# A change to a kernel

A Trainium2 kernel in Tile. Each change is traced through the code before it is run; then its result is given, and at the end why.

## The inputs

From the reference program:

~~~python
D_MODEL = 1024
BATCH = 1
SEQ = 512
DEPTH = 2
N_MIXERS = 3
GLA_HEADS = 4
GLA_DK = D_MODEL // 2 // GLA_HEADS
GLA_DV = D_MODEL // GLA_HEADS
GLA_RANK = 16
GLA_NORMALIZER = 16.0
GLA_CHUNK = 64
GLA_IN = 2 * GLA_HEADS * GLA_DK + 2 * GLA_HEADS * GLA_DV + GLA_RANK
GDN_HEADS = 8
GDN_DK = D_MODEL // GDN_HEADS
GDN_DV = D_MODEL // GDN_HEADS
GDN_CONV = 4
GDN_CHUNK = 64
GDN_CONV_CH = 2 * GDN_HEADS * GDN_DK + GDN_HEADS * GDN_DV
GDN_IN = GDN_CONV_CH + GDN_HEADS * GDN_DV + 2 * GDN_HEADS
SG_WIDTH = D_MODEL
SG_GROUPS = 8
SG_CHUNK = 128
D_FF = ((8 * D_MODEL // 3 + 127) // 128) * 128
FFN_CONV = 3
LN_EPS = 1e-5
RMS_EPS = 1e-6
ALPHA = (2 * DEPTH) ** 0.25
BETA = (8 * DEPTH) ** -0.25
N_GLA_LAYERS = len(range(0, DEPTH, N_MIXERS))
N_GDN_LAYERS = len(range(1, DEPTH, N_MIXERS))
N_SGU_LAYERS = len(range(2, DEPTH, N_MIXERS))
kernel_name = "hybrid_gla_gdn_sgu_convffn_deepnorm"
~~~

The reference program's inputs, by name, type and shape:

~~~text
x: float32 [1, 512, 1024]
gla_w_in: float32 [1, 1024, 3088]
gla_w_gk2: float32 [1, 16, 512]
gla_b_gk: float32 [1, 512]
gla_norm_w: float32 [1, 256]
gla_w_out: float32 [1, 1024, 1024]
gdn_w_in: float32 [1, 1024, 4112]
gdn_conv_w: float32 [1, 4, 3072]
gdn_a_log: float32 [1, 8]
gdn_dt_bias: float32 [1, 8]
gdn_norm_w: float32 [1, 128]
gdn_w_out: float32 [1, 1024, 1024]
sg_w_in: float32 [0, 1024, 2048]
sg_ln_g: float32 [0, 1024]
sg_ln_b: float32 [0, 1024]
sg_w_sp: float32 [0, 8, 128, 128]
sg_b_sp: float32 [0, 8, 128]
sg_w_out: float32 [0, 1024, 1024]
ffn_w_in: float32 [2, 1024, 5632]
ffn_conv_w: float32 [2, 3, 5632]
ffn_w_out: float32 [2, 2816, 1024]
ln_g: float32 [2, 2, 1024]
ln_b: float32 [2, 2, 1024]
~~~

## The kernel

This version passes the check below. Parts that the changes do not touch are left out, as marked.

~~~python
from contextlib import ExitStack
import concourse.bass as bass
import concourse.tile as tile
from concourse import mybir
from concourse.masks import make_identity
from concourse._compat import with_exitstack
F32 = mybir.dt.float32
F32R = mybir.dt.float32r
I32 = mybir.dt.int32
U8 = mybir.dt.uint8
AF = mybir.ActivationFunctionType
ALU = mybir.AluOpType
P = 128
D = 1024
S = 512
NTB = S // P
NC = D // P
DFF = 2816
NF = DFF // P
GH = 4
DH = 8
H0 = 32
ALPHA = 4.0 ** 0.25
FORMS = ("a11", "a22", "a12", "w1", "v2", "v3", "v4")
FOLD_ALL = {"b11": ("a11", 0), "t1": ("w1", 2), "t2": ("v2", 0), "b21": ("a12", 1), "t3": ("v3", 0), "b22": ("v4", 2),
            "t4": ("a22", 0)}
FOLD_NEW = {"b11": "b11", "t1": "b12", "t2": "b22", "b21": "b21", "t3": None, "b22": None, "t4": "b21"}
FOLD = [(n, FOLD_NEW[n], *FOLD_ALL[n]) for n in ("b11", "b21", "t1", "t2", "b22", "t3", "t4")]
LN_EPS = 1e-5
RMS_EPS = 1e-6
GLA_SCALE = 128.0 ** -0.5
GDN_SCALE = 128.0 ** -0.5
GROUPS = ((0, 8), (8, 16), (16, 22))
SLOTS = 45
FFN_SLOTS = 6
FOLDED = 6
AHEAD = 2
RAWB = 3
WB = 4
LOOKAHEAD = 2
TAIL = 4
HEADSTART = 4
INV_DELAY = 31.0
INV_APART = 3.2
CONV_DELAY = 6.0
COLS_DELAY = 64.0
SCORES_APART = 4.0
FIRST_CONVS = 2.0
BASE_PACE = 1.8
RESID_DELAY = 24.0
def c4(t):
    return t.rearrange("p (c i) -> p c i", c=4)
def blk(i, n=P):
    return slice(i * n, i * n + n)
class Trunk:
    def __init__(self, ctx, tc):
        self.tc = tc
        self.nc = nc = tc.nc
        self.n = 0
        ec = ctx.enter_context
        ap = ec(tc.tile_pool(name="acts", bufs=1))
        self.xh = ap.tile([P, NC, S], F32R, name="xh", tag="xh")
        self.xl = ap.tile([P, NC, S], F32R, name="xl", tag="xl")
        self.wp = ec(tc.tile_pool(name="wts", bufs=WB))
        self.hp = ec(tc.tile_pool(name="resid", bufs=2 * NTB))
        self.rp = ec(tc.tile_pool(name="raws", bufs=RAWB))
        self.cp = ec(tc.tile_pool(name="const", bufs=1))
        self.sp = ec(tc.tile_pool(name="small", bufs=4))
        self.pp = ec(tc.tile_pool(name="ps", bufs=8, space=bass.MemoryType.PSUM))
        self.dp = ec(tc.tile_pool(name="scratch", bufs=1, space=bass.MemoryType.DRAM))
        self.mp = None
        self.stage("gla", SLOTS)
        self.resets()
        self.ident = self.keep([P, P], "ident")
        make_identity(nc, self.ident)
        ones = self.keep([P, 32], "one")
        self.one, self.warm, self.eps = (ones[:, i:i + 1] for i in range(3))
        nc.gpsimd.memset(ones, 1.0)
        nc.gpsimd.memset(self.eps, LN_EPS)
        self.h = None
        self.plan = []
        self.issued = 0
        self.loaded = 0
        self.taken = 0
        self.held = 0
        self.look = 1
        self.pin = True
        self.ready = []
        self.dve = 0.0
        self.clk = 0.0
        self.tasks = []
        self.flags = {}
        self.tabled = None
        self.wide = None
        self.block = None
        self.next_block = 0.0
        self.late = []
        self.parts = []
        self.after = ()
        self.first = None
        self.between = None
    def uid(self, s):
        self.n += 1
        return f"{s}_{self.n}"
    def stage(self, name, slots):
        if self.mp is not None:
            self.mp.release()
        self.mp = self.tc.alloc_tile_pool(name=name, bufs=slots, reuse_waits="tile")
    def resets(self):
        self.reset = self.own([P, S], "reset")
        self.nc.vector.memset(self.reset, 1.0)
        self.nc.vector.memset(c4(self.reset)[:, :, 0:1], 0.0)
    def resid(self, s):
        return self.hp.tile([P, S], F32, name=self.uid(s), tag="h")
    def slot(self, s, dt=F32):
        return self.mp.tile([P, S], dt, name=self.uid(s), tag="slot")
    def room(self, s):
        return self.parts.pop(0) if self.parts else self.slot(s, F32R)
    def psum(self, s):
        return self.pp.tile([P, S], F32, name=self.uid(s), tag="bank")
    def small(self, shape, s, dt=F32, bufs=None):
        return self.sp.tile(shape, dt, name=self.uid(s), tag=s, bufs=bufs)
    def own(self, shape, s, dt=F32):
        return self.mp.tile(shape, dt, name=self.uid(s), tag=s, bufs=1)
    def keep(self, shape, s, dt=F32):
        return self.cp.tile(shape, dt, name=self.uid(s), tag=s)
    def spawn(self, gen, delay=0.0):
        self.tasks.append([self.clk + delay, gen])
    def set(self, name, delay=0.0):
        self.flags[name] = self.clk + delay
    def is_set(self, name):
        return name in self.flags and self.flags[name] <= self.clk
    def until(self, name):
        while not self.is_set(name):
            yield 0.4
    def pump(self):
        for t in list(self.tasks):
            if t[0] <= self.clk:
                try:
                    t[0] = self.clk + next(t[1])
                except StopIteration:
                    self.tasks.remove(t)
    def idle(self):
        self.clk = max(self.clk + 0.1, min(t[0] for t in self.tasks))
        self.pump()
    def wait(self, *names):
        while not all(self.is_set(x) for x in names):
            if not self.tasks:
                self.clk += 0.5
            else:
                self.idle()
    def drain(self):
        while self.tasks:
            self.idle()
    def mm(self, out, a, b, start=True, stop=True, joined=False):
        n = 1
        for d in b.shape[1:]:
            n *= d
        self.clk += n * (0.00045 if b.dtype == F32R else 0.00175)
        t = self.nc.tensor.matmul(out, a, b, start=start, stop=stop, skip_group_check=joined)
        if self.pin:
            self.tc.keep_in_program_order(t)
        if n == S:
            self.wide = t
        elif self.block is not None:
            self.behind(t, self.block)
            self.block = None
        return t
    def vec(self, cost, ready=0.0):
        self.dve = max(self.dve, self.clk + 0.2, ready) + cost
        return self.dve
    def tr(self, out, a, n=P):
        self.clk += 0.11
        t = self.nc.tensor.transpose(out, a, self.ident[:n, :n])
        if self.pin:
            self.tc.keep_in_program_order(t)
    def tr4(self, out, a):
        for j in range(4):
            self.tr(out[:, blk(j)], a[:, blk(j)])
    def mm4(self, out, a, b):
        for j in range(4):
            self.mm(out[:, blk(j)], a[:, blk(j)], b[:, blk(j)])
    def block_turn(self, apart):
        while self.clk < self.next_block:
            yield self.next_block - self.clk
        self.next_block = self.clk + apart
        self.block = self.wide
    def plan_fm(self, w, col):
        self.plan.append(("fm", w, col))
    def plan_tm(self, w, row, n, col, slots=False):
        self.plan.append(("tm", w, row, n, col, slots))
    def plan_rep(self, w, col):
        self.plan.append(("rep", w, col))
    def plan_pad(self, pieces):
        self.plan.append(("pad", pieces))
    def plan_out(self, w, row, n, tail=0):
        npair = (n + 1) // 2
        for hf in range(2):
            for cp in range(npair):
                self.plan_tm(w, row + 2 * cp * P, min(2, n - 2 * cp), hf * S, hf == 1 and cp >= npair - tail)
    def plan_fold(self, w, f0, f1):
        group = {"w": w, "f0": f0, "m": (f1 - f0) // 2}
        for name, quarter, _, _ in FOLD:
            for i in range(0, group["m"], 2):
                self.plan.append(("fold", group, name, quarter, i))
    @staticmethod
    def in_slots(item):
        return item[0] == "tm" and item[5]
    def issue(self, item):
# ... lines 210 to 216 left out
        raw = self.rp.tile([P, 1024], F32, name=self.uid("raw"), tag="raw")
        used = 1024
        if item[0] == "fm":
            _, w, col = item
            r3 = raw.rearrange("p (c f) -> p c f", c=NC)
            w3 = w[:, col:col + P].rearrange("(c p) f -> p c f", p=P)
            step = NC if self.issued else NC // 2
            for c in range(0, NC, step):
                (nc.sync if self.issued else nc.scalar).dma_start(r3[:, c:c + step, :], w3[:, c:c + step, :])
        else:
            _, w, row, n, col, _ = item
# ... lines 228 to 240 left out
        wh = self.wp.tile([P, 1024], F32R, name=self.uid("wh"), tag="wh")
        wl = self.wp.tile([P, 1024], F32R, name=self.uid("wl"), tag="wl")
# ... lines 243 to 254 left out
    def issue_rep(self, w, col):
        nc = self.nc
        raw = self.rp.tile([P, 1024], F32, name=self.uid("raw"), tag="raw")
        r3 = raw[:, :P].rearrange("p (c f) -> p c f", c=NC)
        nc.sync.dma_start(r3, w[:, col:col + 16].rearrange("(c p) f -> p c f", p=P))
        self.held += 1
        wt = self.wp.tile([P, 1024], F32R, name=self.uid("wh"), tag="wh").rearrange("p (c f) -> p c f", c=NC)
        w5 = wt[:, :, :96].rearrange("p c (r t f) -> p c r t f", r=3, t=2)
        src = r3.unsqueeze(2).to_broadcast([P, NC, 3, 16])
        self.opening(nc.scalar.copy(w5[:, :, :, 0, :], src),
                     nc.vector.tensor_sub(w5[:, :, :, 1, :], src, w5[:, :, :, 0, :]))
        return wt[:, :, :96]
    def issue_pad(self, pieces):
        nc = self.nc
        raw = self.rp.tile([P, 1024], F32, name=self.uid("raw"), tag="raw")
        r3 = raw[:, :S].rearrange("p (c f) -> p c f", c=NC)
        nc.gpsimd.memset(raw[:, :S], 0.0)
        for w, col, n, at in pieces:
            nc.sync.dma_start(r3[:, :, at:at + n], w[:, col:col + n].rearrange("(c p) f -> p c f", p=P))
        self.held += 1
        wt = self.wp.tile([P, 1024], F32R, name=self.uid("wh"), tag="wh").rearrange("p (c f) -> p c f", c=NC)
        self.split_out(wt[:, :, :64], wt[:, :, 64:], r3)
        self.vec(0.62)
        return wt
    def fold_load(self, group, quarter, i):
        w, m = group["w"], group["m"]
        n = min(2, m - i)
        if quarter == "b21":
            t = self.rp.tile([P, 1024], F32, name=self.uid("raw"), tag="raw")
        else:
            t = self.mp.tile([P, 1024], F32, name=self.uid(quarter), tag="folded", bufs=FOLDED)
        col = (int(quarter[2]) - 1) * S
        rows = w.rearrange("(c p) f -> p c f", p=P)
        c0 = group["f0"] + 2 * i + int(quarter[1]) - 1
        src = rows[:, c0:c0 + 2 * n - 1:2, col:col + S]
        self.nc.sync.dma_start(t[:, :n * S].rearrange("p (j f) -> p j f", j=n), src)
        group[quarter, i] = t
    def issue_fold(self, group, name, quarter, i):
        nc = self.nc
# ... lines 294 to 302 left out
        wh = self.wp.tile([P, 1024], F32R, name=self.uid("wh"), tag="wh")
        wl = self.wp.tile([P, 1024], F32R, name=self.uid("wl"), tag="wl")
# ... lines 305 to 307 left out
    def prefetch(self):
        while self.issued < min(len(self.plan), self.taken + self.look):
            self.load_ahead(self.issued + 1)
            item = self.plan[self.issued]
            if self.held == WB and not self.in_slots(item):
                break
            self.ready.append(self.issue(item))
            self.issued += 1
        self.load_ahead(self.taken + self.look + AHEAD)
    def load_ahead(self, until):
        self.loaded = max(self.loaded, self.issued)
        while self.loaded < min(len(self.plan), until) and self.plan[self.loaded][0] == "fold":
            _, group, _, quarter, i = self.plan[self.loaded]
            if quarter:
                self.fold_load(group, quarter, i)
            self.loaded += 1
    def weight(self):
        self.taken += 1
        self.prefetch()
        return self.ready.pop(0)
    def spend(self):
        self.held -= 1
        self.prefetch()
    def fm_mms(self, ps, w, lo, hi, late=False):
        o = ps[:, lo:hi]
        if not isinstance(w, list):
            m = w.shape[2]
            for c in range(NC):
                for i, x in enumerate((self.xh, self.xl)):
                    self.mm(ps[:m, lo:hi], w[:, c, :m], x[:, c, lo:hi], c + i == 0, c + i == NC)
                if c % 2:
                    self.pump()
            return
        if late:
# ... lines 342 to 344 left out
            else:
                order = (0, 0, xh), (0, 0, xl), (1, 0, xh), (1, 0, xl), (0, 1, xh), (1, 1, xh)
            for n, (i, part, x) in enumerate(order):
                for c in range(4):
                    self.mm(o, w[i][part][:, blk(c)], x[:, 4 * i + c, lo:hi], n + c == 0, n == 5 and c == 3)
                if n == 2 and self.between:
                    self.between()
# ... lines 352 to 355 left out
        for c in range(NC):
            xh, xl = self.xh[:, c, lo:hi], self.xl[:, c, lo:hi]
            wh, wl = (t[:, blk(c % 4)] for t in w[c // 4])
            self.mm(o, wh, xh, c == 0, False)
            self.mm(o, wh, xl, False, False)
            self.mm(o, wl, xh, False, c == NC - 1)
            if c % 2:
                self.pump()
    def fm_items(self, items):
        start = 0 if all(self.is_set(("x", tb)) for tb in range(NTB)) else HEADSTART
        first = items[:start]
        ws, banks = [], []
        for turn, half in enumerate((0, 1) if first else ()):
            self.wait(("x", 2 * half), ("x", 2 * half + 1))
            for i, f in enumerate(first):
                if not turn:
                    ws.append(self.weight())
                    banks.append(self.psum("fm"))
                self.fm_mms(banks[i], ws[i], half * 256, half * 256 + 256, self.pin and not turn and i < 2)
                if turn:
                    self.spend()
# ... lines 377 to 383 left out
    def tm_terms(self, ps, ah, al, wh, wl, first, last, joined=False):
        self.mm(ps, ah, wh, first, False, joined)
        self.mm(ps, ah, wl, False, False, joined)
        self.mm(ps, al, wh, False, last, joined)
    def tm_half(self, a, n, tail, done, slots=False, pieces=1):
        npair = (n + 1) // 2
        ps = [[self.psum("tm") for _ in range(pieces if tb == NTB - 1 else 1)] for tb in range(NTB)]
        def terms(tb, cp, w, piece=None):
            for i in range(len(ps[tb])) if piece is None else (piece,):
                cols = blk(i, S // len(ps[tb]))
                for j in range(min(2, n - 2 * cp)):
                    c = 2 * cp + j
                    self.tm_terms(ps[tb][i][:, cols], *a(c, tb), *(t[:, cols] for t in w[j]), c == 0, c == n - 1)
            self.pump()
# ... lines 398 to 414 left out
    def x_tm(self, done):
        a = lambda c, tb: (self.xh[:, c, blk(tb)], self.xl[:, c, blk(tb)])
        self.tm_half(a, NC, 1, done)
# ... lines 418 to 477 left out
    def exp_ln_table(self):
        load = self.nc.scalar.preload_act_table_set("natural_log_exp_and_others")
        self.tc.keep_in_program_order(load)
        self.table(load)
    def behind(self, ins, other):
        self.tc.add_manual_dep(
            ins.ins, other.ins.name,
            mybir.DependencyInfo(mybir.DependencyClass.NoSync, mybir.DependencyReason.DATA), reason="order")
    def table(self, ins):
        if self.tabled is not None:
            self.behind(ins, self.tabled)
        self.tabled = ins
    def split_out(self, dst_h, dst_l, src):
        return self.nc.scalar.copy(dst_h, src), self.nc.vector.tensor_sub(dst_l, src, dst_h)
    def opening(self, *parts):
        if self.first is not None:
            for ins, other in zip(parts, self.first):
                self.behind(ins, other)
        self.first = parts
    def rsqrt(self, y, x, n):
        nc = self.nc
        t = self.small([P, n], f"rs_t{n}", bufs=2)
        yi = y.bitcast(I32)
        nc.vector.tensor_single_scalar(yi, x.bitcast(I32), 1, op=ALU.logical_shift_right)
        nc.vector.tensor_scalar(yi, yi, -1.0, float(0x5F3759DF), op0=ALU.mult, op1=ALU.add)
        nc.vector.tensor_scalar_mul(x, x, -0.5)
        for _ in range(3):
            nc.vector.tensor_mul(t, y, x)
            nc.vector.tensor_mul(t, t, y)
            nc.vector.scalar_tensor_tensor(y, t, 1.5, y, ALU.add, ALU.mult)
    def columns(self, specs):
        loads = []
        for i, (rows, n, dst) in enumerate(specs):
            if i % 4 == 0:
                t = self.slot("rows")
# ... lines 513 to 516 left out
        ps, at = self.psum("cols"), 0
# ... lines 518 to 520 left out
        at = 0
        for _, n, dst in loads:
            self.nc.vector.tensor_copy(dst, ps[:, at:at + n])
            at += n
    def x_part(self, tb, hf):
        ps = self.psum("xT")
        self.tr4(ps, self.h[tb][hf])
        xs = (slice(None), slice(4 * hf, 4 * hf + 4), blk(tb))
        parts = self.split_out(self.xh[xs], self.xl[xs], c4(ps))
        if hf:
            self.set(("x", tb))
        return parts
    def load_x(self, x):
        nc = self.nc
        self.h = [[self.resid("h") for _ in range(2)] for _ in range(NTB)]
        def load(tb, hf):
            nc.sync.dma_start(self.h[tb][hf], x[blk(tb), blk(hf, S)])
            self.set(("h", tb, hf))
# ... lines 539 to 542 left out
        self.look = 0
        self.tc.keep_in_program_order(nc.scalar.copy(self.warm, self.one))
        ps = self.psum("warm")
        for _ in range(2):
# ... lines 547 to 559 left out
        def between():
            self.opening(*self.x_part(1, 1))
            self.look = 1
            self.prefetch()
            for tb in range(2, NTB):
                for hf in range(2):
                    load(tb, hf)
            self.look = LOOKAHEAD
        self.between = between
        def second():
            for tb in range(2, NTB):
                for hf in range(2):
                    self.last = self.x_part(tb, hf)
                yield 1.2
            for t, row in self.late:
                nc.gpsimd.tensor_copy(t[:, :1], self.xl[:, NC - 1, S - 1:].bitcast(F32))
                nc.gpsimd.dma_start(t, row.partition_broadcast(P))
        self.spawn(second(), 7.0)
    def ln_consts(self, g, b):
        self.lg, self.lb = self.keep([P, 4 * NC], "lg"), self.keep([P, 4 * NC], "lb")
        self.keep([P, 24], "pad")
        self.specs = [(w.rearrange("i j (c p) -> (i j c) p", p=P), 4 * NC, t)
                      for w, t in ((g, self.lg), (b, self.lb))]
    def ln_begin(self, li, g, b):
        self.li = li
        self.gb = None
        self.gb_rows = (g, b)
        for tb in range(NTB):
            self.flags.pop(("x", tb), None)
    def ln_gb(self, room=None):
        if self.gb is None:
            self.gb = []
            for src in self.gb_rows:
                for hf in range(2):
                    t = room.pop(0) if room else self.slot("gb")
                    self.nc.sync.dma_start(t, src[blk(hf, S)].partition_broadcast(P))
                    self.gb.append(t)
        return self.gb
    def sqrt_table(self):
        load = self.nc.scalar.preload_act_table_set("sqrt_and_others")
        self.tc.keep_in_program_order(load)
        self.table(load)
# ... lines 602 to 617 left out
    def ln(self, tb, spill=False):
# ... lines 619 to 629 left out
        for hf in range(2):
# ... lines 631 to 641 left out
            else:
                nc.scalar.copy(self.xh[xs], c4(xf))
            nc.vector.tensor_sub(self.xl[xs], c4(xf), self.xh[xs])
            ready = self.vec(0.7, self.clk + (2.6 if hf else 0.0))
# ... lines 646 to 664 left out
        def center(mv):
            for hf in range(2):
                nc.vector.scalar_tensor_tensor(h[hf], h[hf], mv[:, 0:1], gb[hf], ALU.subtract, ALU.mult)
# ... lines 668 to 688 left out
        def affine():
            for hf in range(2):
                for tb in range(NTB):
                    t = self.h[tb][hf]
                    nc.vector.tensor_mul(t, t, gb[hf])
                    nc.vector.tensor_add(t, t, gb[2 + hf])
                    self.set(("h", tb, hf))
                    yield 1.8
        self.spawn(affine(), 9.0)
    def ffn_plan(self, w_in, w_out):
        for f0, f1 in GROUPS:
            for f in range(f0, f1):
                self.plan_fm(w_in, f * P)
                self.plan_fm(w_in, DFF + f * P)
            if f1 < NF:
                self.plan_fold(w_out, f0, f1)
            else:
                for hf in range(2):
                    for f in range(f0, f1, 2):
                        self.plan_tm(w_out, f * P, min(2, f1 - f), hf * S, True)
    def ffn_consts(self, conv_w):
        cw = self.keep([P, 6 * NF], "ffn_cw" + str(len(self.specs)))
        rows = conv_w.rearrange("k (b p) -> (k b) p", p=P)
        n = 4 * NF
        self.specs += [(rows[:n], n, cw[:, :n]), (rows[n:], 2 * NF, cw[:, n:])]
        return cw
    def ffn_conv(self, ps, cw, b, a):
        nc = self.nc
        tap = lambda k: cw[:, k * 2 * NF + b:k * 2 * NF + b + 1]
        nc.scalar.activation(a, ps, AF.Identity, scale=tap(2))
        for d in (1, 2):
            nc.vector.scalar_tensor_tensor(a[:, d:], ps[:, :S - d], tap(2 - d), a[:, d:], ALU.mult, ALU.add)
        return a
    def ffn(self, cw, li, g, b, final, out=False):
        nc = self.nc
        self.stage(f"ffn{li}", FFN_SLOTS)
        fine = lambda: tuple(self.mp.tile([P, 1792], F32R, name=self.uid(n), tag=n, bufs=4) for n in ("fh", "fl"))
        for gi, (f0, f1) in enumerate(GROUPS):
            act, items, forms = {}, [], []
            last = gi == len(GROUPS) - 1
            if last:
                self.parts = [t[:, blk(i, S)] for _ in range(4) for t in fine() for i in range(3)]
                for _ in range(FOLDED):
                    t = self.mp.tile([P, 1024], F32, name=self.uid("b"), tag="folded", bufs=FOLDED)
                    self.parts += [t[:, blk(i, S)].bitcast(F32R) for i in range(2)]
            for f in range(f0, f1):
                def gate(ps, f=f):
                    a = self.ffn_conv(ps, cw, f, self.slot("conv"))
                    nc.scalar.activation(a, a, AF.Gelu)
                    act[f] = a
                def up(ps, f=f, f1=f1):
                    odd = (f - f0) % 2
                    if not odd:
                        t = self.mp.tile([P, 2048], F32, name=self.uid("form"), tag="form", bufs=2)
# ... lines 743 to 760 left out
                def plain(ps, f=f, f1=f1):
                    u = self.ffn_conv(ps, cw, NF + f, self.slot("conv"))
                    nc.vector.tensor_mul(u, u, act.pop(f))
                    t = self.room("gh"), self.room("gl")
                    self.split_out(*t, u)
                    forms.append(t)
                    if f == f1 - 3:
                        self.look = 5
                items += [gate, plain if last else up]
            self.fm_items(items)
            if last:
                self.drain()
                self.ln_begin(li, g, b)
                if out:
                    t = self.mp.tile([P, 2048], F32, name=self.uid("form"), tag="form", bufs=2)
# ... lines 776 to 781 left out
    def folded(self, forms, first):
# ... lines 783 to 787 left out
        def update(name, r, ps):
            low, high = (r, 0), (r, 1)
            top, right = (2 + r, 0), (2 + r, 1)
            at, op = {"b11": (top, ALU.add), "t1": (high, ALU.add), "t2": (right, ALU.subtract), "b21": (top, ALU.add),
                      "t3": (high, ALU.subtract), "b22": (right, ALU.add), "t4": (low, ALU.add)}[name]
            tb, hf = at
            h = self.h[tb][hf]
# ... lines 795 to 802 left out
        for name, _, form, at in FOLD:
# ... lines 804 to 820 left out
    def split_y(self, y, hf, sg):
        for tb in range(NTB):
            ps = self.psum("yT")
            self.tr4(ps, sg[tb][hf])
            y[tb][hf] = t = self.slot("yh", F32R), self.slot("yl", F32R)
            self.split_out(*t, ps)
            self.set(("y", tb, hf), 1.5)
    def gates(self, nw, width, sg):
        nc = self.nc
        r = S // width
        for hf in range(2):
            def done(tb, ps, hf=hf):
                t = self.slot("sg")
                nc.scalar.activation(t, ps, AF.Silu)
                t3 = t.rearrange("p (r d) -> p r d", r=r)
                nc.vector.tensor_mul(t3, t3, nw.unsqueeze(1).to_broadcast([P, r, width]))
                sg[tb][hf] = t
                self.set(("sg", tb, hf), 2.0)
            self.x_tm(done)
    def gla_plan(self, w_in, w_out):
        for hd in range(GH):
            self.plan_fm(w_in, hd * P)
            self.plan_fm(w_in, 512 + hd * P)
            if hd == 0:
                self.plan_rep(w_in, 3072)
        for base in (1024, 2048):
            for hf in range(2):
                for cp in range(NC // 2):
                    self.plan_tm(w_in, 2 * cp * P, 2, base + hf * S)
        self.plan_out(w_out, 0, NC, TAIL)
    def gla_consts(self, w_gk2, b_gk, norm_w):
        nc = self.nc
        self.gk2 = self.own([96, S], "gk2", F32R)
        def factor():
            raw = self.slot("gk")
            nc.gpsimd.tensor_copy(raw[:, :1], self.xl[:, NC - 1, 255:256].bitcast(F32))
            for i in range(6):
                nc.gpsimd.dma_start(raw[16 * i:16 * i + 16, :], w_gk2)
            yield 8.0
            yield from self.until(("x", NTB - 1))
            self.behind(nc.scalar.copy(self.gk2, raw[:96, :]), self.last[0])
            self.behind(nc.vector.tensor_sub(self.gk2[32:64, :], raw[32:64, :], self.gk2[32:64, :]), self.last[1])
        self.spawn(factor(), 3.0)
# ... lines 864 to 874 left out
    def gla(self, li, g, b):
# ... lines 876 to 880 left out
        for _ in range(GH):
# ... lines 882 to 884 left out
        def lr_done(ps):
            self.exp_ln_table()
            nc.scalar.copy(lr[:96, :], ps[:96, :])
            nc.vector.tensor_sub(lr[64:96, :], ps[64:96, :], lr[64:96, :])
            for hd in range(GH):
                self.spawn(prepare(hd), 4.0 + 6.0 * hd)
        def qk_done(ps, hd, which):
            t = self.slot("qk")
            if which == 0:
                nc.scalar.mul(t, ps, GLA_SCALE)
                q[hd] = t
            else:
                nc.scalar.copy(t, ps)
                k[hd] = t
                self.set(("qk", hd), 1.0)
        def prepare(hd):
            ps = self.psum("z")
            self.mm(ps, self.gk2[:, blk(hd)], lr[:96, :])
            z, na = self.slot("z"), self.slot("na")
            nc.scalar.activation(z, ps, AF.Identity, bias=self.b_gk[:, hd:hd + 1])
# ... lines 905 to 959 left out
        def turn(hd):
            pk = self.psum("kt")
            self.tr4(pk, prep[hd][3])
            kts[hd] = self.slot("kt")
            nc.scalar.copy(kts[hd], pk)
        def core(hd):
            yield from self.until(("prep", hd))
# ... lines 967 to 970 left out
            for ck in range(4):
                early, late = blk(2 * ck, 64), blk(2 * ck + 1, 64)
                self.mm(pa[:64, early], ke[:, early], qe[:, early])
                self.mm(pa[64:, late], ke[:, late], qe[:, late])
                self.mm(pa[:64, late], cx[:, early], cx[:, late])
            scr = sct[hd]
            for rows, cols in ((slice(0, 64), slice(0, P)), (slice(64, P), slice(64, P))):
# ... lines 978 to 985 left out
            yield 2.0
            vh, v0 = hd // 2, (hd % 2) * 256
            yield from self.until(("v", 3, vh))
            if hd > 0:
                yield from self.until(("outs", hd - 1))
            kt, kts[hd] = kts[hd], None
            vv = [v[ck][vh][:, v0:v0 + 256] for ck in range(4)]
            st, o[hd] = ([self.slot(s), self.slot(s)] for s in ("state", "o"))
            half = lambda t, ck: t[ck // 2][:, blk(ck % 2, 256)]
            pd = [self.psum("ds") for _ in range(2)]
            for ck in range(3):
                self.mm(half(pd, ck), kt[:, blk(ck)], vv[ck])
            for ck in range(3):
                if ck == 0:
                    nc.vector.tensor_copy(half(st, ck), half(pd, ck))
                else:
                    nc.vector.scalar_tensor_tensor(half(st, ck), half(st, ck - 1), dec[:, ck:ck + 1], half(pd, ck),
                                                   ALU.mult, ALU.add)
            yield 1.2
            self.set(("outs", hd))
            po = [self.psum("o") for _ in range(2)]
            for ck in range(4):
                self.mm(half(po, ck), scr[:, blk(ck)], vv[ck], True, ck == 0)
                if ck > 0:
                    self.mm(half(po, ck), qd[:, blk(ck)], half(st, ck - 1), False, True)
            for i in range(2):
                nc.scalar.copy(o[hd][i], po[i])
            for ck in range(4):
                nc.scalar.activation(half(po, ck), half(po, ck), AF.Square, accum_out=ss[:, hd, ck:ck + 1])
            yield 1.0
            prep[hd] = None
# ... lines 1017 to 1035 left out
        for hf in range(2):
            def v_done(tb, ps, hf=hf):
                v[tb][hf] = t = self.slot("v")
                nc.scalar.copy(t, ps)
                self.set(("v", tb, hf), 2.4)
            self.x_tm(v_done)
# ... lines 1042 to 1045 left out
    def mixer_out(self, y, li, g, b, final=None):
        self.ln_begin(li, g, b)
        def a(c, tb):
            hf = c // 4
            self.wait(("y", tb, hf))
            return tuple(t[:, blk(c % 4)] for t in y[tb][hf])
        self.out_proj(a, NC, True, self.ln)
    def gdn_plan(self, w_in, w_out):
        for hd in range(DH):
            if hd == HEADSTART:
                self.plan_pad([(w_in, 4096, 8, 0), (w_in, 4104, 8, H0)])
            self.plan_fm(w_in, 1024 + hd * P)
        for base in (2048, 0):
            for hd in range(DH):
                self.plan_fm(w_in, base + hd * P)
        for hf in range(2):
            for cp in range(NC // 2):
                self.plan_tm(w_in, 2 * cp * P, 2, 3072 + hf * S)
        self.plan_out(w_out, 0, NC, TAIL)
    def gdn_consts(self, conv_w, a_log, dt_bias, norm_w):
        nc = self.nc
        self.gdn_cw = self.keep([P, 96], "gdn_cw")
        self.specs.append((conv_w.rearrange("k (b p) -> (k b) p", p=P), 96, self.gdn_cw))
        self.gdn_nw = self.keep([P, P], "gdn_nw")
        self.late.append((self.gdn_nw, norm_w))
        self.gdn_al = self.keep([P, 2], "gdn_al")
        nc.gpsimd.dma_start(self.gdn_al[H0:H0 + 8, 0:1], a_log.unsqueeze(1))
        nc.gpsimd.dma_start(self.gdn_al[H0:H0 + 8, 1:2], dt_bias.unsqueeze(1))
    def gdn_conv(self, ps, b, a):
        nc = self.nc
        tap = lambda k: self.gdn_cw[:, k * 24 + b:k * 24 + b + 1]
        nc.scalar.activation(a, ps, AF.Identity, scale=tap(3))
        for d in (1, 2, 3):
            self.conv = nc.vector.scalar_tensor_tensor(a[:, d:], ps[:, :S - d], tap(3 - d), a[:, d:],
                                                       ALU.mult, ALU.add)
        self.table(nc.scalar.activation(a, a, AF.Silu))
        return a
    def gdn(self, li, g, b):
# ... lines 1084 to 1100 left out
        def ba_done(ps):
            self.exp_ln_table()
            z, na = self.slot("z"), self.slot("na")
            nc.scalar.copy(z[:64, :], ps[64:, :])
            nc.vector.tensor_add(z[:64, :], z[:64, :], ps[:64, :])
            self.table(nc.scalar.activation(ba[:8, :], z[:8, :], AF.Exp, scale=-1.0))
# ... lines 1107 to 1145 left out
        def squares(hd):
            for i in (hd, hd + 1):
                pt = self.psum("qT")
                self.tr4(pt, q[i])
                for ck in range(4):
                    nc.scalar.activation(pt[:, blk(ck)], pt[:, blk(ck)], AF.Square, accum_out=ssq[:, 0, i, ck:ck + 1])
                self.set(("ssq", 0, i))
        def k_done(ps, hd):
            k[hd] = self.gdn_conv(ps, 8 + hd, self.resid("conv"))
            if hd % 2:
                delay = CONV_DELAY + (FIRST_CONVS if hd < HEADSTART else 0.0)
                self.spawn(k_task(hd - 1), delay)
                self.spawn(k_task(hd), delay)
        def q_done(ps, hd):
            q[hd] = self.gdn_conv(ps, hd, self.slot("conv"))
            if hd % 2:
                self.spawn(q_task(hd - 1), CONV_DELAY)
        def k_task(hd):
            pg = self.psum("pg")
            self.mm4(pg, k[hd], k[hd])
            am[hd] = a = self.slot("am")
            nc.scalar.copy(a, pg)
            dg = self.slot("dg")
            nc.gpsimd.affine_select(c4(dg), c4(a), pattern=[[0, 4], [1, P]], compare_op=ALU.is_equal,
# ... lines 1170 to 1185 left out
                u = hd // 4 * 64 + qq * 16 + hd % 4 * 4
                (nc.gpsimd, nc.sync)[qq % 2].dma_start(self.dblk[u:u + 4].rearrange("c j i -> j c i"), c4(a)[r, :, r])
            self.set(("am", hd), 2.0)
        def q_task(hd):
            squares(hd)
            for i in (hd, hd + 1):
                yield from self.until(("am", i))
            for i in (hd, hd + 1):
                pq = self.psum("pq")
                self.mm4(pq, k[i], q[i])
                nc.vector.tensor_mul(pj[i], pj[i], pq)
                nc.gpsimd.affine_select(c4(pj[i]), c4(pj[i]), pattern=[[0, 4], [1, P]], compare_op=ALU.is_ge,
                                        fill=0.0, base=0, channel_multiplier=-1)
                self.set(("pj", i), 2.0)
        tt = self.mp.tile([P, 2 * S], F32, name=self.uid("tt"), tag="tt", bufs=1)
        m2 = self.mp.tile([P, 2 * S], F32, name=self.uid("m2"), tag="m2", bufs=1)
        t3 = tt.rearrange("p (i c) -> p i c", i=32)
        m3 = m2.rearrange("p (j i) -> p j i", j=32)
        nc.gpsimd.memset(tt, 0.0)
        nc.gpsimd.memset(tt[:, 0:1024:33], 1.0)
        def base():
            for hd in range(DH):
                yield from self.until(("am", hd))
            yield 2.0
            nc.sync.dma_start(m2, self.dblk.rearrange("u j i -> u (j i)"))
            yield 4.0
            tmp = self.mp.tile([P, 256], F32, name=self.uid("tmp"), tag="tmp", bufs=1)
            for j in range(31):
                n, m = 31 - j, j + 1
                tv = tmp[:, :n * m].rearrange("p (i c) -> p i c", i=n)
                nc.vector.tensor_tensor(tv, m3[:, j, j + 1:].unsqueeze(2).to_broadcast([P, n, m]),
                                        t3[:, j, :m].unsqueeze(1).to_broadcast([P, n, m]), ALU.mult)
                nc.vector.tensor_add(t3[:, j + 1:, :m], t3[:, j + 1:, :m], tv)
                if j % 3 == 2:
                    yield BASE_PACE
            nc.vector.tensor_copy(m2.rearrange("p (c i) -> p c i", c=32), t3.rearrange("p i c -> p c i"))
            nc.sync.dma_start(self.dinv.rearrange("u c i -> u (c i)"), m2)
            nc.sync.dma_start(self.dinvt.rearrange("u i c -> u (i c)"), tt)
            for pair in range(4):
                t = self.slot("T")
                t8 = t.rearrange("p (u i) -> p u i", u=8)
                nc.gpsimd.memset(t8[:32, :, 32:], 0.0)
                for hd in (2 * pair, 2 * pair + 1):
                    rm[hd] = self.slot("rm")
                    nc.gpsimd.memset(rm[hd], 0.0)
                for qq in range(4):
                    rw = blk(qq, 32)
                    u = pair // 2 * 64 + qq * 16 + pair % 2 * 8
                    if qq < 3:
                        nc.sync.dma_start(t8[rw, :, blk(qq % 2, 32)],
                                          self.dinvt[u:u + 8].rearrange("u i c -> i u c"))
                    for i in range(2):
                        (nc.sync, nc.gpsimd)[qq % 2].dma_start(
                            c4(rm[2 * pair + i])[rw, :, rw],
                            self.dinv[u + 4 * i:u + 4 * i + 4].rearrange("c j i -> j c i"))
                parts.append(t8)
                if pair == 0:
                    self.spawn(inverses(), INV_DELAY)
                yield 4.5
        parts = []
        def inverses():
            low, up = slice(0, 32), slice(32, 64)
            units = [(i, ck, 4 * i + ck) for i in range(2) for ck in range(4)]
            views = {}
            def views_of(pair):
                if pair not in views:
                    both = (2 * pair, 2 * pair + 1)
                    views[pair] = ([c4(am[hd]) for hd in both], [c4(rm[hd]) for hd in both], parts[pair], self.slot("V"))
                return views[pair]
            def quarter(k):
                if k < 4:
                    a, _, t8, vs = views_of(k)
                    pv = [self.psum("V") for _ in range(2)]
                if k > 0:
                    _, r, t0, v0 = views_of(k - 1)
                    pr = [self.psum("R") for _ in range(2)]
                for i, ck, u in units:
                    w = blk(u, 32)
                    for n, o in ((0, 0), (1, 64)):
                        m = slice(o + 32, o + 64)
                        if k < 4:
                            self.mm(pv[n][m, w], a[i][o:o + 32, ck, m], t8[o:o + 32, u, low])
                        if k > 0:
                            self.mm(pr[n][o:o + 32, w], v0[m, w], r[i][m, ck, m])
                    if k > 0:
                        self.mm(pr[0][up, w], r[i][up, ck, up], v0[up, w])
                if k < 4:
                    nc.scalar.copy(vs[up, :256], pv[0][up, :256])
                    nc.vector.tensor_copy(vs[96:, :256], pv[1][96:, :256])
                if k > 0:
                    nc.scalar.copy(t0[up, :, low], pr[0][up, :256].rearrange("p (u i) -> p u i", u=8))
                    for n, o in enumerate((0, 64)):
                        for i in range(2):
                            nc.vector.tensor_copy(r[i][o:o + 32, :, o + 32:o + 64],
                                                  pr[n][o:o + 32, blk(i)].rearrange("p (c i) -> p c i", c=4))
            def half(k):
                if k < 4:
                    a, _, t8, vs = views_of(k)
                    pv = self.psum("V")
                if k > 0:
                    _, r, _, v0 = views_of(k - 1)
                    pr = self.psum("R")
                for i, ck, u in units:
                    w = blk(u, 64)
                    if k < 4:
                        self.mm(pv[64:, w], a[i][:64, ck, 64:], t8[:64, u, :])
                    if k > 0:
                        self.mm(pr[:64, w], v0[64:, w], r[i][64:, ck, 64:])
                if k < 4:
                    nc.scalar.copy(vs[64:, :], pv[64:, :])
                if k > 0:
                    for i in range(2):
                        nc.vector.tensor_copy(r[i][:64, :, 64:], pr[:64, blk(i, 256)].rearrange("p (c i) -> p c i", c=4))
                        am[2 * k - 2 + i] = None
                        self.set(("rm", 2 * k - 2 + i), 1.0)
            for step, k in ((quarter, 0), (quarter, 1), (quarter, 2), (half, 0), (quarter, 3), (half, 1), (quarter, 4),
                            (half, 2), (half, 3), (half, 4)):
                yield from self.block_turn(INV_APART)
                step(k)
                yield 0.1
        vc = [None, None]
        def v_done(ps, hd):
            vc[hd % 2] = self.gdn_conv(ps, 16 + hd, self.slot("conv"))
            if hd % 2:
                self.spawn(v_task(list(vc), hd - 1), 2 * CONV_DELAY)
        def norms(which, to):
            for hd in range(DH):
                yield from self.until(("ssq", which, hd))
            yield 2.0
            x = self.small([P, 32], "gd_x")
            nc.vector.tensor_scalar_add(x, ssq[:, which].rearrange("p h c -> p (h c)"), RMS_EPS)
            y = to.rearrange("p h c -> p (h c)")
            self.rsqrt(y, x, 32)
            if which:
                nc.vector.scalar_tensor_tensor(y, x, -2.0, y, ALU.mult, ALU.mult)
            self.set(("norms", which), 3.0)
        def v_task(t, hd):
            g, h = divmod(hd, 4)
            if h == 0:
                yield from self.until(("norms", 1))
                v[g] = [self.slot("v") for _ in range(4)]
                self.set(("room", g))
            else:
                yield from self.until(("room", g))
            for i in range(2):
                pt = self.psum("vT")
                self.tr4(pt, t[i])
                for ck in range(4):
                    nc.scalar.mul(v[g][ck][:, blk(h + i)], pt[:, blk(ck)], rk[:, hd + i, ck:ck + 1])
                self.set(("v", hd + i), 1.0)
            yield 0.0
        ss, r2 = keep("gd_ss"), keep("gd_r2")
        sg = [[None, None] for _ in range(NTB)]
        y = [[None, None] for _ in range(NTB)]
        def chain(g):
            heads = [(blk(h), 4 * g + h) for h in range(4)]
            for _, hd in heads:
                yield from self.until(("v", hd))
                yield from self.until(("rm", hd))
                yield from self.until(("pj", hd))
            yield from self.until("decays")
            s = self.slot("state")
            for ck in range(4):
                sl, one = blk(ck), slice(ck, ck + 1)
                vv = yy = v[g][ck]
                if ck > 0:
                    ps = self.psum("ks")
                    for w, hd in heads:
                        self.mm(ps[:, w], k[hd][:, sl], s[:, w])
                    yy = self.slot("yy")
                    for w, hd in heads:
                        nc.vector.scalar_tensor_tensor(yy[:, w], ps[:, w], neb[:, hd, one], vv[:, w],
                                                       ALU.mult, ALU.add)
                    yield 1.2
                ps = self.psum("vn")
                for w, hd in heads:
                    self.mm(ps[:, w], rm[hd][:, sl], yy[:, w])
                vn = self.slot("vn")
                for w, hd in heads:
                    nc.scalar.mul(vn[:, w], ps[:, w], bp[:, hd, one])
                if ck < 3:
                    ps = self.psum("kT")
                    kd = self.slot("kd")
                    for w, hd in heads:
                        self.tr(ps[:, w], k[hd][:, sl])
                    for w, hd in heads:
                        nc.scalar.mul(kd[:, w], ps[:, w], ebl[:, hd, one])
                if ck > 0:
                    ps = self.psum("qs")
                    for w, hd in heads:
                        self.mm(ps[:, w], q[hd][:, sl], s[:, w])
                    for w, hd in heads:
                        nc.vector.tensor_scalar_mul(vv[:, w], ps[:, w], eb[:, hd, one])
                yield 1.4
                if ck < 3:
                    ps = self.psum("s")
                    for w, hd in heads:
                        self.mm(ps[:, w], kd[:, w], vn[:, w])
                    if ck == 0:
                        nc.vector.tensor_copy(s, ps)
# ... lines 1386 to 1390 left out
                for w, hd in heads:
                    self.mm(ps[:, w], pj[hd][:, sl], vn[:, w])
                if ck == 0:
                    nc.vector.tensor_copy(vv, ps)
# ... lines 1395 to 1413 left out
        def finish(hf):
            for tb in range(NTB):
                yield from self.until(("sg", tb, hf))
            yield from self.until(("r2", hf))
            for tb in range(NTB):
                t = sg[tb][hf]
                for hd in range(4 * hf, 4 * hf + 4):
                    w = blk(hd % 4)
                    nc.vector.scalar_tensor_tensor(t[:, w], v[hf][tb][:, w], r2[:, hd, tb:tb + 1], t[:, w],
                                                   ALU.mult, ALU.mult)
            yield 2.4
            self.split_y(y, hf, sg)
# ... lines 1426 to 1463 left out
):
# ... lines 1465 to 1469 left out
    t.hd = t.dp.tile([S, D], F32, name="hd", tag="hd")
    t.dblk = t.dp.tile([P, 32, 32], F32, name="dblk", tag="dblk")
    t.drow = t.dp.tile([DH, S], F32, name="drow", tag="drow")
    t.dinv = t.dp.tile([P, 32, 32], F32, name="dinv", tag="dinv")
    t.dinvt = t.dp.tile([P, 32, 32], F32, name="dinvt", tag="dinvt")
# ... lines 1475 to 1486 left out
_INS = ['x', 'gla_w_in', 'gla_w_gk2', 'gla_b_gk', 'gla_norm_w', 'gla_w_out', 'gdn_w_in', 'gdn_conv_w', 'gdn_a_log',
        'gdn_dt_bias', 'gdn_norm_w', 'gdn_w_out', 'ffn_w_in', 'ffn_conv_w', 'ffn_w_out', 'ln_g', 'ln_b']
_OUTS = [((1, 512, 1024), 'float32')]
def kernel(**inputs):
# ... lines 1491 to 1497 left out
    for name in _INS:
        a = _np.ascontiguousarray(inputs[name])
        arrays[f"in_{name}_dram"] = a
        args.append(nc.dram_tensor(f"in_{name}_dram", a.shape, _mybir.dt.from_np(a.dtype), kind="ExternalInput").ap())
    for i, (shape, dtype) in enumerate(_OUTS):
        dt = _mybir.dt.from_np(_np.dtype(dtype))
        args.append(nc.dram_tensor(f"out_{i}_dram", shape, dt, kind="ExternalOutput").ap())
# ... lines 1505 to 1510 left out
~~~

## The check

Each version is built for the chip and then run in the instruction-level simulator with its race detector on. The run must end, and the outputs must be finite and agree with the reference within bounds. A version can fail by a data race, a semaphore race, a deadlock, NaN or inf, wrong values, a read of memory that it has not written, or a refusal by the build. The simulator fills memory that was never written with NaN and refuses most reads of bytes that still belong to an earlier tile. Tile gives a tile its slot at its first write; tiles of one tag take their slots in the order in which the code first writes them, while other ready work may be reordered; a deadlock over slots is found when the kernel is built.

## Change 1, to the kernel above

~~~diff
--- before.py
+++ after.py
@@ -40,7 +40,7 @@
 LOOKAHEAD = 2
 TAIL = 4
 HEADSTART = 4
-INV_DELAY = 31.0
+INV_DELAY = 32.0
 INV_APART = 3.2
 CONV_DELAY = 6.0
 COLS_DELAY = 64.0
@@ -1253,55 +1253,56 @@
                     views[pair] = ([c4(am[hd]) for hd in both], [c4(rm[hd]) for hd in both], parts[pair], self.slot("V"))
                 return views[pair]
             def quarter(k):
+                ps = self.psum("VR")
                 if k < 4:
                     a, _, t8, vs = views_of(k)
-                    pv = [self.psum("V") for _ in range(2)]
                 if k > 0:
                     _, r, t0, v0 = views_of(k - 1)
-                    pr = [self.psum("R") for _ in range(2)]
+                pv, pr = ps[:, 256:], ps[:, :256]
                 for i, ck, u in units:
                     w = blk(u, 32)
-                    for n, o in ((0, 0), (1, 64)):
+                    for o in (0, 64):
                         m = slice(o + 32, o + 64)
                         if k < 4:
-                            self.mm(pv[n][m, w], a[i][o:o + 32, ck, m], t8[o:o + 32, u, low])
+                            self.mm(pv[m, w], a[i][o:o + 32, ck, m], t8[o:o + 32, u, low])
                         if k > 0:
-                            self.mm(pr[n][o:o + 32, w], v0[m, w], r[i][m, ck, m])
+                            self.mm(pr[o:o + 32, w], v0[m, w], r[i][m, ck, m])
                     if k > 0:
-                        self.mm(pr[0][up, w], r[i][up, ck, up], v0[up, w])
+                        self.mm(pr[up, w], r[i][up, ck, up], v0[up, w])
                 if k < 4:
-                    nc.scalar.copy(vs[up, :256], pv[0][up, :256])
-                    nc.vector.tensor_copy(vs[96:, :256], pv[1][96:, :256])
+                    nc.scalar.copy(vs[up, :256], pv[up, :])
+                    nc.vector.tensor_copy(vs[96:, :256], pv[96:, :])
                 if k > 0:
-                    nc.scalar.copy(t0[up, :, low], pr[0][up, :256].rearrange("p (u i) -> p u i", u=8))
-                    for n, o in enumerate((0, 64)):
+                    nc.scalar.copy(t0[up, :, low], pr[up, :].rearrange("p (u i) -> p u i", u=8))
+                    for o in (0, 64):
                         for i in range(2):
                             nc.vector.tensor_copy(r[i][o:o + 32, :, o + 32:o + 64],
-                                                  pr[n][o:o + 32, blk(i)].rearrange("p (c i) -> p c i", c=4))
+                                                  pr[o:o + 32, blk(i)].rearrange("p (c i) -> p c i", c=4))
             def half(k):
+                ps = self.psum("VR")
                 if k < 4:
                     a, _, t8, vs = views_of(k)
-                    pv = self.psum("V")
                 if k > 0:
                     _, r, _, v0 = views_of(k - 1)
-                    pr = self.psum("R")
                 for i, ck, u in units:
                     w = blk(u, 64)
                     if k < 4:
-                        self.mm(pv[64:, w], a[i][:64, ck, 64:], t8[:64, u, :])
+                        self.mm(ps[64:, w], a[i][:64, ck, 64:], t8[:64, u, :])
                     if k > 0:
-                        self.mm(pr[:64, w], v0[64:, w], r[i][64:, ck, 64:])
+                        self.mm(ps[:64, w], v0[64:, w], r[i][64:, ck, 64:])
                 if k < 4:
-                    nc.scalar.copy(vs[64:, :], pv[64:, :])
+                    nc.scalar.copy(vs[64:, :], ps[64:, :])
                 if k > 0:
                     for i in range(2):
-                        nc.vector.tensor_copy(r[i][:64, :, 64:], pr[:64, blk(i, 256)].rearrange("p (c i) -> p c i", c=4))
+                        nc.vector.tensor_copy(r[i][:64, :, 64:], ps[:64, blk(i, 256)].rearrange("p (c i) -> p c i", c=4))
                         am[2 * k - 2 + i] = None
                         self.set(("rm", 2 * k - 2 + i), 1.0)
-            for step, k in ((quarter, 0), (quarter, 1), (quarter, 2), (half, 0), (quarter, 3), (half, 1), (quarter, 4),
-                            (half, 2), (half, 3), (half, 4)):
+            for k in range(7):
                 yield from self.block_turn(INV_APART)
-                step(k)
+                if k < 5:
+                    quarter(k)
+                if k > 1:
+                    half(k - 2)
                 yield 0.1
         vc = [None, None]
         def v_done(ps, hd):
~~~

### Trace

1. The diff, hunk by hunk.
- `INV_DELAY` 31.0 to 32.0: the spawn delay of `inverses()` in the Python trace clock.
- `quarter`: `pv[0..1]` and `pr[0..1]` (up to four tiles of tag "bank") become one tile `ps`, with `pv = ps[:, 256:]` and `pr = ps[:, :256]`. Matmul outputs and the copies out are renamed.
- `half`: `pv` and `pr` become one tile `ps`, partitions 64:128 for V and 0:64 for R.
- The driver loop: ten turns become seven. Turn k runs `quarter(k)` for k < 5 and `half(k - 2)` for k > 1.

2. Shape of the tile. `psum` gives `[P, S]` float32, 512 × 4 = 2048 bytes per partition, one bank. `units` has u = 0..7 and `w = blk(u, 32)` spans 0..256, which fits both 256-column views. In `half`, `w = blk(u, 64)` spans 0..512, the whole tile. All indices are in bounds. PSUM demand falls, so no space sum is needed.

3. Regions in `quarter`. Does one output overwrite another?
- o = 0: `pv[m, w]` is partitions 32:64, columns 256+32u. `pr[0:32, w]` is partitions 0:32, columns 32u.
- o = 64: `pv[m, w]` is partitions 96:128, columns 256+32u. `pr[64:96, w]` is partitions 64:96, columns 32u.
- `pr[up, w]` is partitions 32:64, columns 32u.
The five regions are disjoint. Every matmul has `start=True, stop=True` from the defaults of `mm`. The Trainium skill, "PSUM — Partial Sum Buffer", states that a first matmul clears the written-bits over bank × quadrant but leaves the data. Nothing accumulates here, so cleared bits are harmless.

4. Reads against writes. For k < 4, `pv[up, :]` and `pv[96:, :]` are read, and both are written over all 256 columns. For k > 0, `pr[up, :]`, `pr[0:32, blk(i)]` and `pr[64:96, blk(i)]` are read, with columns 0..256 all written. At k = 0 only V regions are written and read, at k = 4 only R regions. No unwritten PSUM is read. All outputs start at 0, 32, 64 or 96, and the readers are ScalarE and VectorE, both legal on PSUM.

5. ScalarE and VectorE now read one bank. `nc.scalar.copy(vs[up, :256], pv[up, :])` reads quadrant 1 and `nc.vector.tensor_copy(vs[96:, :256], pv[96:, :])` reads quadrant 3. The R copies use ScalarE on quadrant 1 and VectorE on quadrants 0 and 2. The two engines never share a quadrant, and Tile serializes two different engines on one bank within a tile. This suspicion closes.

6. Order of the new loop. The sequence is: q0; q1; q2, h0; q3, h1; q4, h2; h3; h4. The old sequence was q0, q1, q2, h0, q3, h1, q4, h2, h3, h4. The order of steps is identical, and only the turns are merged. `half(0)` reads `t8[:64, u, :]` of pair 0, finished by `quarter(1)` in `t0[up, :, low]`. `half(1)` reads `r[i][64:, ck, 64:]` of pair 0, also finished by `quarter(1)`, and `v0[64:]` from `half(0)`. `half(4)` follows `quarter(4)` and `half(3)`. The data order holds on first, middle and last trips.

7. Is `parts[pair]` present when `views_of` asks? `base` appends a pair every 4.5 clock units or somewhat more, so the fourth stands at about 13.5 after the spawn. `inverses` starts at 32.0. All four are in the list before `quarter(0)`. The flags `("rm", hd)` are still set in `half(1..4)`, covering heads 0..7, so `chain` is released. The earlier finish shifts the allocation order of "slot" and "bank" tiles against lines left out of `gdn` and `chain`, which cannot be summed here.

8. Two TensorE writes into one bank. The row tile of a matmul is set by the start partition of its operands: the Trainium skill, "TensorE: Matmul & The Clock Gate", states that the row position follows where `lhsT` and `rhs` start in SBUF, and that matmuls on different row groups run concurrently, starting about 4 ns apart. The old assignment:
- `pv[0]`: operands `a[i][0:32]`, `t8[0:32]`, row tile 0 only.
- `pv[1]`: operands at 64:96, row tile 64 only.
- `pr[0]`: `v0[32:64]`, `r[i][32:64]` in both of its matmuls, row tile 32 only.
- `pr[1]`: operands at 96:128, row tile 96 only.
- `half`: `pv` had operands at 0:64, `pr` had operands at 64:128.
Each bank was written from exactly one row tile. This resolves why the passing code spent four banks on data that fit in one.

9. The same trace after the change. In `quarter(0)`, u = 0: the first matmul writes `ps[32:64, 256:288]` from row tile 0, the next writes `ps[96:128, 256:288]` from row tile 64. They are adjacent on TensorE and land in one bank. What orders the second behind the completion of the first? The regions do not overlap, so there is no data dependency. `keep_in_program_order(t)` and `behind` with `DependencyClass.NoSync` fix issue order only. Tile gives two TensorE instructions queue order and no semaphore, which is not enough across row tiles. The PSUM page quotes the vendor's tiling guide: different row tiles cannot access the same bank at the same time, and software must synchronise them. No printed line does so.

10. Does the quadrant rescue it? The measured error in the skill is for one bank × quadrant, and the pair in `quarter(0)` uses quadrants 1 and 3. In `quarter(1)`, u = 0, the sequence is: row 0 to quadrant 1, row 32 to quadrant 0, row 64 to quadrant 3, row 96 to quadrant 2, row 32 to quadrant 1. Then u = 1 opens with row 0 to quadrant 1. So `self.mm(pr[up, w], r[i][up, ck, up], v0[up, w])` from row tile 32 and `self.mm(pv[m, w], a[i][o:o + 32, ck, m], t8[o:o + 32, u, low])` at o = 0 from row tile 0 are back to back, in one bank and one quadrant, 32 fp32 columns each. That meets even the narrow form of the rule, seven times in each of `quarter(1)`, `quarter(2)` and `quarter(3)`.

11. `half(k)` for k = 1..3 alternates row tile 0 into partitions 64:128 and row tile 64 into partitions 0:64 of one bank. The quadrants differ, so this breaks only the per-bank form. `half(0)`, `half(4)` use one row tile each and are clean.

12. Weighing. Values, bounds, written-before-read and step order all close. The remaining fault is the unsynchronised pair of TensorE writes from different row tiles into one PSUM bank, present on every schedule: first in `quarter(0)` per bank, at the latest in `quarter(1)` per bank × quadrant. A slot deadlock from the shifted trace order is only possible and rests on unprinted lines. The operands themselves are legal, so a refusal at build ranks lower. The forecast is a PSUM bank conflict reported as a data race.

Verdict before the run: it fails with a data race (chance of passing: 17 in 100).

### Result

The version failed with a data race.

~~~text
PsumBankConflict: PSUM bank conflict (core 0): PE WRITE(VR_974_6393) and the earlier PE WRITE(VR_974_6393) both use PSUM bank 5, partitions 32-63, and nothing orders them: the earlier instruction is PE instruction #3525 and engine PE is only synchronized with PE instructions through #3516. PSUM collision: two Tensor Engine matmuls from different row tiles (stationary operands at SBUF partitions 0 and 32, tiling mode 32x32) write the same PSUM bank quadrant (partitions 32-63 and 32-63) without ordering. The PE array runs different row tiles of one tiling mode concurrently; on trn2 this is NRT error 1004 (PSUM_COLLISION) at 4 or more fp32 columns per matmul and silently wrong sums at 1-2 columns.
Prior Instruction I-6395 :  PE Matmult wait:S[Activation_49]>=565 out=[dt.float32@VR_974_6393_set+16640:[[512, 32], [1, 32]]] in=[dt.float32@T_935_6104_set:[[512, 32], [1, 32]], dt.float32@am_817_5162_set+32:[[512, 32], [1, 32]]] start_tensor_calc=True stop_tensor_calc=True tile_size=(32, 32) tile_position=(0, 32) 
Current Instruction I-6399 :  PE Matmult out=[dt.float32@VR_974_6393_set+16384:[[512, 32], [1, 32]]] in=[dt.float32@V_973_6362_set+16384:[[512, 32], [1, 32]], dt.float32@rm_926_6034_set+16416:[[512, 32], [1, 32]]] start_tensor_calc=True stop_tensor_calc=True tile_size=(32, 32) tile_position=(32, 32) 
~~~

## Trying a fix

Step 10 found it: `VR_974_6393` takes I-6395, a `pv` matmul with stationary `am_817` at partition 0, and I-6399, the `pr[up, w]` matmul with stationary `rm_926` at partition 32, unordered in bank 5, partitions 32-63. `quarter` needs separate V and R banks; the readers can stay.

~~~diff
--- before.py
+++ after.py
@@ -1254,10 +1254,10 @@
                 return views[pair]
             def quarter(k):
-                ps = self.psum("VR")
                 if k < 4:
                     a, _, t8, vs = views_of(k)
+                    pv = self.psum("V")[:, :256]
                 if k > 0:
                     _, r, t0, v0 = views_of(k - 1)
-                pv, pr = ps[:, 256:], ps[:, :256]
+                    pr = self.psum("R")[:, :256]
                 for i, ck, u in units:
                     w = blk(u, 32)
~~~

In `pv`, row tiles 0 and 64 write quadrants 1 and 3; in `pr`, row tile 32 writes quadrants 0 and 1 and row tile 96 writes quadrant 2. No quadrant has two row tiles, nor has one in `half`. A merged turn takes at most three banks, where the old `quarter` alone took four. The remaining risks are a checker stricter than bank × quadrant for `half`, and the merged turns shifting slot order against left-out lines. Chance of passing: 82 in 100.

The patched version passed the check.

The run confirms the two-tile patch in the simulator; it was not run on a chip. The patch cures the fault: `pv` and `pr` no longer share a bank. It gives up the single tile in `quarter` for k = 1..3 and keeps the seven turns. "`quarter` needs separate V and R banks" is too strong: only `pr[up, w]` shares a quadrant with `pv`. Under the vendor's per-bank rule, `pv`, `pr` and `half` at k = 1..3 would still need mending.

## Why change 1 failed

The rule comes from the message and the Trainium skill, "PSUM — Partial Sum Buffer": matmuls from different row tiles of one tiling mode must not write one bank quadrant unordered, even at disjoint columns. Before the change, the separate tiles `pv[0]` and `pr[0]` protected these lines. At 32 columns per matmul, both sources give error 1004 on a chip. The vendor's wider per-bank form, which the skill quotes, is untested here.

The trace in hindsight. Step 10 decided it: it found row tiles 0 and 32 writing partitions 32-63 of one bank in `quarter(1)`. It named the adjacent pair across u = 0 and u = 1; the message reports the earlier pair of the same two lines inside u = 0, four instructions apart.

Of the two forms in step 12, "first in `quarter(0)` per bank" is not the one this check applies: row tiles 0 and 64 on quadrants 1 and 3 were not reported. That per-bank pattern, from steps 9 and 11, stays in `quarter` and `half` of the patched version, which passed.

Step 7 rested partly on left-out lines of `gdn` and `chain`; no slot deadlock stopped the build.

To carry over. When several PSUM tiles of small matmuls are merged into one bank, list for each matmul the start partition of its operands and the 32-partition quadrant of its output. Two different row tiles of one tiling mode on one quadrant of a bank can collide even at disjoint columns, and program order on TensorE does not separate them.
